# A change to a kernel

A Trainium2 kernel in raw Bass. Each change is traced through the code before it is run; then its result is given, and at the end why.

## The inputs

From the reference program:

~~~python
D_MODEL = 1024
BATCH = 1
SEQ = 512
DEPTH = 2
CHUNK = 64
Q_BLOCK = 128
DSA_Q_BLOCK = 64
ROPE_THETA = 10000.0
HEAD_DIM = 64
LN_EPS = 1e-5
DIFF_HEADS = 4
DIFF_V_DIM = 2 * HEAD_DIM
DSA_HEADS = 8
IDX_HEADS = 4
DSA_TOPK_MAX = 256
IDX_W_SCALE = (IDX_HEADS * HEAD_DIM) ** -0.5
FOX_HEADS = 8
N_BRANCH = 3
BRANCH_WIDTH = 512
N_EXPERTS = 32
N_GROUPS = 4
EXPERTS_PER_GROUP = N_EXPERTS // N_GROUPS
TOP_K = 2
D_EXPERT = 512
MOE_BLOCK = 128
DEEPNORM_ALPHA = (2 * DEPTH) ** 0.25
DEEPNORM_BETA = (8 * DEPTH) ** -0.25
DIFF_QK_WIDTH = DIFF_HEADS * 2 * HEAD_DIM
DIFF_V_WIDTH = DIFF_HEADS * DIFF_V_DIM
DSA_WIDTH = DSA_HEADS * HEAD_DIM
IDX_Q_WIDTH = IDX_HEADS * HEAD_DIM
FOX_WIDTH = FOX_HEADS * HEAD_DIM
IN_SPLITS = (DIFF_QK_WIDTH, DIFF_QK_WIDTH, DIFF_V_WIDTH,
             DSA_WIDTH, DSA_WIDTH, DSA_WIDTH,
             IDX_Q_WIDTH, HEAD_DIM, IDX_HEADS,
             FOX_WIDTH, FOX_WIDTH, FOX_WIDTH, FOX_HEADS,
             N_BRANCH * D_MODEL)
def setup_inputs(seed: int = 0) -> dict:
    key = jax.random.key(seed)
    ks = jax.random.split(key, 20)
    def nrm(k, shape, scale):
        return jax.random.normal(k, shape, jnp.float32) * scale
    x = nrm(ks[0], (BATCH, SEQ, D_MODEL), 1.0)
    offset = jax.random.randint(ks[1], (BATCH, 1), 0, SEQ, dtype=jnp.int32)
    positions = offset + jnp.arange(SEQ, dtype=jnp.int32)[None, :]
    return {
        'x': x,
        'positions': positions,
        'ln_in_g': 1.0 + nrm(ks[2], (D_MODEL,), 0.02),
        'ln_in_b': nrm(ks[3], (D_MODEL,), 0.02),
        'w_in': nrm(ks[4], (DEPTH, D_MODEL, IN_WIDTH), D_MODEL ** -0.5),
        'b_forget': 3.0 + nrm(ks[5], (DEPTH, FOX_HEADS), 0.5),
        'diff_lam': nrm(ks[6], (DEPTH, 4, HEAD_DIM), 0.1),
        'diff_norm_g': 1.0 + nrm(ks[7], (DEPTH, DIFF_V_DIM), 0.02),
        'w_br': nrm(ks[8], (DEPTH, N_BRANCH, BRANCH_WIDTH, D_MODEL),
                    BRANCH_WIDTH ** -0.5 * DEEPNORM_BETA),
        'w_o': nrm(ks[9], (DEPTH, D_MODEL, D_MODEL), D_MODEL ** -0.5 * DEEPNORM_BETA),
        'ln1_g': 1.0 + nrm(ks[10], (DEPTH, D_MODEL), 0.02),
        'ln1_b': nrm(ks[11], (DEPTH, D_MODEL), 0.02),
        'w_router': nrm(ks[12], (D_MODEL, N_EXPERTS), D_MODEL ** -0.5),
        'b_router': nrm(ks[13], (N_EXPERTS,), 0.01),
        'w_gate': nrm(ks[14], (DEPTH, N_EXPERTS, D_MODEL, D_EXPERT), D_MODEL ** -0.5),
        'w_up': nrm(ks[15], (DEPTH, N_EXPERTS, D_MODEL, D_EXPERT), D_MODEL ** -0.5),
        'w_down': nrm(ks[16], (DEPTH, N_EXPERTS, D_EXPERT, D_MODEL),
                      D_EXPERT ** -0.5 * DEEPNORM_BETA),
        'ln2_g': 1.0 + nrm(ks[17], (DEPTH, D_MODEL), 0.02),
        'ln2_b': nrm(ks[18], (DEPTH, D_MODEL), 0.02),
    }
def setup_inputs(seed=0):
    import zlib
    import numpy as np
    out = dict(_drawn_inputs(seed))
    spreads = {}
    factors = {'diff_norm_g': 3.552}
    for name, (base, spread) in spreads.items():
        noise = np.random.default_rng([zlib.crc32(name.encode()), seed]).standard_normal(out[name].shape)
        drawn = base * np.exp(spread * noise) if base else spread * noise
        out[name] = __import__('jax').numpy.asarray(drawn.astype(out[name].dtype))
    for name, factor in factors.items():
        out[name] = (out[name] * factor).astype(out[name].dtype)
    return out
~~~

## The kernel

This version passes the check below. Parts that the changes do not touch are left out, as marked.

~~~python
import math
from contextlib import ExitStack
import numpy as np
import concourse.bass as bass
from concourse import mybir
ALU = mybir.AluOpType
ACT = mybir.ActivationFunctionType
AX = mybir.AxisListType
F32 = mybir.dt.float32
BF16 = mybir.dt.bfloat16
I32 = mybir.dt.int32
F32R = mybir.dt.float32r
# ... lines 13 to 15 left out
NT = T // P
D = 1024
KD = D // P
# ... lines 19 to 34 left out
BW = 512
KB = BW // P
# ... lines 37 to 40 left out
BRANCHES = ("f", "d", "s")
WBR = dict(d=0, s=1, f=2)
PAIRS = 4
NSTEP = PAIRS * NT
NDUO = NSTEP // 2
Q_ORDER = (0, 3, 1, 2)
BR_AT = (3, 4, 5, 6)
# ... lines 48 to 52 left out
NTURN = NEXP // EPT
# ... lines 54 to 70 left out
UNIT = PIECE // 4
# ... lines 72 to 76 left out
    def __init__(self, book, name, sem, turns=NTURN):
        self.book, self.sem, self.turns = book, sem, turns
# ... lines 79 to 81 left out
        book.live[name] = self.n
    def tick(self, key=None, by=1):
        s = self.book.scope
        self.n[s] += by
        if key is not None:
            self.marks[key] = (s, self.n[s])
        return by
# ... lines 89 to 102 left out
    def at(self, key, l=0, i=NTURN - 1):
        s, n = self.marks.get(key, ("pre", 0))
        return self.value(s, n, l, i)
    def start(self, l=0, i=0):
        return self.value(self.book.scope if self.book.scope == "pair" else "layer", 0, l, i)
# ... lines 108 to 111 left out
        self.totals, self.marks, self.live, self.where, self.scope = {}, {}, {}, {}, "pre"
# ... lines 113 to 119 left out
        self.full = Signal(book, f"bank{b}", full)
        self.read = read
def trunk(nc, book, ins, out):
# ... lines 123 to 128 left out
    with ExitStack() as ctx:
# ... lines 130 to 134 left out
        bank = [Bank(book, b, ps[:, b, :], ctx.enter_context(nc.semaphore(f"bank{b}_full")),
                     ctx.enter_context(nc.semaphore(f"bank{b}_read"))) for b in range(8)]
# ... lines 137 to 164 left out
        br = sb("br", [P, NEXP])
# ... lines 166 to 173 left out
        rstd = sb("rstd", [P, NT])
        with nc.sbuf_tensor("scr_r", [P, 18176], F32R) as scr_r:
            pass
        scr = sb("scr", [P, 18176])
# ... lines 178 to 209 left out
        ln_params = {key: (at[:, 0:D], at[:, D:2 * D]) for key, at in ln_at.items()}
# ... lines 211 to 289 left out
        h_ready = signal("h_ready")
# ... lines 291 to 307 left out
        y_ready = signal("y_ready")
# ... lines 309 to 312 left out
        wo_ready = signal("wo_ready")
# ... lines 314 to 357 left out
        units = [(name, q) for name in pieces if name[1:] != "br" and name[:2] != "wo" and name != "fv"
# ... lines 359 to 399 left out
        def wait_unit_used(eng, name, q, l):
# ... lines 401 to 403 left out
            else:
                b = book.where.get(key, 0)
                eng.wait_ge(bank[b].full.sem, bank[b].full.at(key, l))
        last_reader = {"wo0": ("m", NT - 1, 0), "wo1": ("m", NT - 1, 1)}
        for b in BRANCHES:
# ... lines 409 to 411 left out
        piece_no = {p_: n for n, p_ in enumerate(PIECES)}
# ... lines 413 to 418 left out
        def heads_of(part, br, n):
            head = part[:, n // NT, :]
            if br == "d":
                return head[:, tok(tile_of(n))]
# ... lines 423 to 429 stand in the diff
            return (4, 6, 0, 2)[t] + half
        def h_bank(key, t, half):
            return 2 * (t % 2) + half if key == "ln1" else c_bank(t, half)
        def width(t):
# ... lines 434 to 438 left out
        def tok(t):
            return slice(t * P, (t + 1) * P)
        def two(q):
            return slice(2 * q * P, 2 * (q + 1) * P)
        def half_rows(q):
            return slice(64 * q, 64 * q + 64)
        with nc.Block() as block:
# ... lines 446 to 456 left out
            def alone(eng):
                eng.sem_inc(idle, 1)
# ... lines 459 to 475 left out
            def _(sp):
# ... lines 477 to 509 left out
                with sp.Fori(0, DEPTH) as l:
                    book.scope = "layer"
                    one = bass.ds(l, 1)
                    def multiplied(key, i=NTURN - 1):
                        b = book.where.get(key, 0)
                        sp.wait_ge(bank[b].full.sem, bank[b].full.at(key, l, i))
                        alone(sp)
                    def released(name):
                        if name in last_reader:
                            multiplied(last_reader[name])
                        elif name == "fv":
                            b = c_bank(NT - 1, 0)
                            sp.wait_ge(bank[b].full.sem, bank[b].full.start(l))
# ... lines 523 to 526 left out
                    for n, name in enumerate(pieces):
# ... lines 528 to 530 left out
                        if n == MRING:
                            sp.wait_ge(h_ready.sem, h_ready.start(l))
# ... lines 533 to 586 left out
                    def gate_up_quarters(e, landed):
# ... lines 588 to 590 left out
                        for q in range(4):
                            cut = slice(q * UNIT, (q + 1) * UNIT)
# ... lines 593 to 620 left out
                    for q in range(4):
                        cut = slice(q * UNIT, (q + 1) * UNIT)
                        sp.dma_start(down_s[:, cut], w_down[one, last].rearrange("o q p c -> p (o q c)")[:, cut]).then_inc(
# ... lines 624 to 647 left out
                    with sp.If(l < DEPTH - 1):
                        index_weights(slice(DEPTH - 1, DEPTH), "idx next")
                    multiplied(("c", 0, 1))
                book.scope = "post"
                for t in range(NT):
                    sp.wait_ge(h_ready.sem, h_ready.at(("ln2", t), DEPTH - 1))
# ... lines 654 to 658 left out
            def _(pe):
                mm = nc.tensor.matmul
                turn = {"pj": 0}
                def free(b, l=0, i=0):
                    pe.wait_ge(bank[b].read, bank[b].full.now(l, i))
                def filled(ins, b, key):
                    book.where[key] = b
                    ins.then_inc(bank[b].full.sem, bank[b].full.tick(key))
# ... lines 667 to 674 stand in the diff
                            kd = 4 * half + k
                            ins = nc.tensor.transpose(bank[b].t[:, k * P:(k + 1) * P],
                                                      h[:, t, kd * P:(kd + 1) * P], ident)
                        filled(ins, b, (key, t, half))
                def split_product(out, a, b, first, last):
                    mm(out, a[0], b[1], start=first, stop=False)
                    mm(out, a[1], b[0], start=False, stop=False)
                    return mm(out, a[0], b[0], start=False, stop=last)
                def unit(name, q, l):
                    pe.wait_ge(lo_ready.sem, lo_ready.start(l) - 1 + q if unit_no[name, q] < 2 else lo_ready.at((name, q), l))
                    parts = [unit_part(part, name, q) for part in (w_hi, w_lo)]
                    return lambda k, c=slice(None): [part[:, k, c] for part in parts]
                def hT(k, c=slice(None)):
                    return hT_hi[:, k, c], hT_lo[:, k, c]
                def values_ahead(key, t, l=0, turn_in=None):
                    pe.wait_ge(hT_ready.sem, hT_ready.at((key, t), l))
                    b = c_bank(t, 0)
                    free(b, l)
                    for k in range(KD):
# ... lines 694 to 697 left out
                        cut = slice(k % 2 * BW, (k % 2 + 1) * BW)
                        ins = split_product(bank[b].t, hT(k, tok(t)), (fv_hi(k // 2)[:, cut], fv_lo(k // 2)[:, cut]),
                                            k == 0, k == KD - 1)
                    filled(ins, b, ("fv", key, t))
                def project(key, l, name, q, b=None):
                    if b is None:
                        b = turn["pj"] % 4
                        turn["pj"] += 1
                    w = unit(name, q, l)
                    free(b, l)
                    for k in range(KD):
                        ins = split_product(bank[b].t, w(k), hT(k), k == 0, k == KD - 1)
                    filled(ins, b, key)
# ... lines 711 to 717 stand in the diff
                    turn["pj"] += 1
                    free(b, l)
                    for k in range(KD):
                        ins = split_product(bank[b].t[0:KEY_W, :], w(k), hT(k), k == 0, k == KD - 1)
                    filled(ins, b, "ik")
                    for q, key in ((1, "iq0"), (2, "iq1")):
                        project(key, l, "idx", q)
                    project(("fq", 0), l, "fq", 0, 4)
                    pe.wait_ge(roped.sem, roped.at("iq1", l))
                    for t in range(1, NT):
                        if t == 2:
                            pe.wait_ge(iwT_ready.sem, iwT_ready.at("iwT", l))
                            alone(pe)
                            free(6, l)
# ... lines 732 to 736 left out
                        for hd in range(IDX_H):
                            free(hd, l)
                            rows = slice(HD * (hd % 2), HD * (hd % 2) + HD)
# ... lines 740 to 743 left out
                def queries_keys_values(br, l):
                    for what in "qk":
                        name = br + what
                        projected([(name, n) for n in range(KB)], l, name, int(what == "q"))
# ... lines 748 to 750 left out
                    first = turn["pj"]
                    turn["pj"] += NT
                    for q in range(4):
                        w = unit(name, q, l)
                        for t in range(NT):
                            b = (first + t) % 4 if t < 2 else (5, 7)[t % 2]
                            if q == 0:
                                free(b, l)
# ... lines 759 to 763 left out
                            ins.then_inc(unit_used.sem, unit_used.tick((name, q)))
                def attention(br, l):
                    if br == "f":
                        pe.wait_ge(cum_ready.sem, cum_ready.at("cum", l))
                    else:
# ... lines 769 to 780 stand in the diff
                                free(2 * (n % 2) + j, l)
                        for n in duo:
                            p, t = n // NT, tile_of(n)
                            for j in range(2):
                                rows = slice(HD * j, HD * j + HD)
# ... lines 786 to 825 left out
                    def values(n):
                        p, t = n // NT, tile_of(n)
                        b = o_bank(br, n)
                        cut = slice(n % 2 * P, (n % 2 + 1) * P)
# ... lines 830 to 847 left out
                        elif n % 2:
                            filled(ins, b, ("o", br, n))
                            bank[b].full.marks["o", br, n - 1] = bank[b].full.marks["o", br, n]
                            book.where["o", br, n - 1] = b
                    def turn_normed(n):
                        b = o_bank(br, n)
                        free(b, l)
                        filled(nc.tensor.transpose(bank[b].t[:, 0:P], onorm[n % 2], ident), b, ("on", n))
                    def between(m, part):
                        if m < NDUO:
                            gate_half(2 * m + part)
                        else:
                            for c in (2 * part, 2 * part + 1):
                                widen(br, c, range(KB - 1), l)
                    for m in range(NDUO + 1):
                        now, before, normed = ((2 * m - k, 2 * m - k + 1) for k in (0, 2, 4))
                        if m < NDUO:
                            scores(now)
                        for part in range(2):
                            if m >= 1:
                                turn_probs(before[part])
                            if part and br == "d" and m >= 2:
# ... lines 870 to 886 stand in the diff
                    cut = slice(c * P, (c + 1) * P)
                    for k in parts:
                        b = br_bank(br, c)
                        if k == 0:
                            free(b, l)
                        if c == 0 and k == 0:
                            pe.wait_ge(wbr_ready.sem, wbr_ready.at((br, KB - 1), l))
                            for n in ((NSTEP - NT - 2, NSTEP - NT - 1) if br == "d" else (NSTEP - NT - 1,)):
                                heads_rounded(br, n, l)
                        if c == 0 and k == KB - 1:
                            for n in ((NSTEP - 2, NSTEP - 1) if br == "d" else (NSTEP - 1,)):
                                heads_rounded(br, n, l)
                        ins = split_product(bank[b].t, (wbr_hi(k)[:, cut], wbr_lo(br, k)[:, cut]),
                                            (oT_hi[:, k, :], oT_lo[:, k, :]), k == 0, k == KB - 1)
                    if KB - 1 in parts:
                        filled(ins, b, ("br", br, c))
                def gated_output(br, l):
                    for c in range(4):
                        widen(br, c, (KB - 1,), l)
                    for c in range(4, KD):
                        widen(br, c, range(KB) if br_bank(br, c) < 4 else (KB - 1,), l)
                def output(l):
# ... lines 909 to 926 stand in the diff
                    free(4, l)
                    for t in range(NT - 1):
                        if t:
                            turned(t, l)
# ... lines 931 to 935 left out
                    in_sbuf(4, "router before", l)
                    alone(pe)
                    free(6, l)
# ... lines 939 to 943 left out
                    transpose_tile("ln1", NT - 1, l)
# ... lines 945 to 1018 left out
                def expert_turn(l, i):
                    def piece_landed(e, m):
                        s, n = expert_slot(e, m), piece_no[e, m]
                        pe.wait_ge(land[s].sem, land[s].at(("first", SLOT_ORDER.index(s)), l) + 16 * CUTS_AFTER_FIRST[n])
# ... lines 1023 to 1100 left out
                for b in range(4, 8):
                    pe.sem_inc(bank[b].full.sem, bank[b].full.tick())
                    pe.sem_inc(bank[b].read, 1)
                pe.sem_inc(over_y.sem, over_y.tick())
                count_blocks(pe)
                with pe.Fori(0, DEPTH) as l:
# ... lines 1107 to 1119 left out
                    for b in range(8):
                        pe.wait_ge(bank[b].read, bank[b].full.now(l))
# ... lines 1122 to 1135 left out
            def _(act):
                rope_n = [0]
                split = [0]
                def filled(b, key, l=0, i=NTURN - 1):
                    act.wait_ge(bank[b].full.sem, bank[b].full.at(key, l, i))
                def in_sbuf(b, key, l=0, i=NTURN - 1):
                    act.wait_ge(bank[b].read, bank[b].full.at(key, l, i))
                def copy(dst, b, src, scale=1.0):
                    nc.scalar.activation(dst, src, ACT.Copy, scale=scale).then_inc(bank[b].read, 1)
# ... lines 1145 to 1152 left out
                def split_to(last, l):
                    while split[0] <= unit_no[last]:
                        name, q = units[split[0]]
                        s = in_slot[name]
                        act.wait_ge(land[s].sem, land[s].start(l) if name == "idx" else land[s].at(name, l))
                        if split[0] >= 2:
                            wait_unit_used(act, *units[split[0] - 2], l)
                        nc.scalar.activation(unit_part(w_hi, name, q), raw_unit(name, q), ACT.Copy).then_inc(
                            hi_ready.sem, hi_ready.tick((name, q)))
                        split[0] += 1
# ... lines 1163 to 1179 left out
                def take_z(key, l, scale=1.0, after=None):
# ... lines 1181 to 1191 left out
                    ins.then_inc(bank[b].read, 1)
                def take_keys(l):
                    r = rope_n[0]
                    rope_n[0] += 1
                    b = book.where.get("ik", 0)
# ... lines 1197 to 1204 left out
                def plain(key, dst, l, sc):
                    b = book.where.get(key, 0)
# ... lines 1207 to 1211 left out
                    act.wait_ge(ffe_ready.sem, ffe_ready.at("ffe", l))
                    nc.scalar.activation(ffe, ffe, ACT.Exp).then_inc(act_seq.sem, act_seq.tick("ffe"))
                def logarithm(l):
                    act.wait_ge(act_seq.sem, act_seq.at("ffe", l))
# ... lines 1216 to 1221 stand in the diff
                    for what in "qk":
                        for n in range(KB):
                            key = (br + what, n)
                            if key != ("fk", KB - 1):
                                split_to(units[unit_no[key] + 2], l)
                            sc = SCALE if what == "q" else 1.0
                            if br == "f":
                                if key != ("fq", 0):
                                    plain(key, (qT if what == "q" else kT)[:, n, :], l, sc)
                                split_to(units[unit_no[key] + 2], l)
# ... lines 1232 to 1237 left out
                    split_to((br + "g0", 0), l)
                    for t in range(NT if br != "f" else 0):
                        b = book.where.get((br + "v", t), 0)
# ... lines 1241 to 1245 left out
                    act.wait_ge(land[s].sem, land[s].at(br + "br", l))
# ... lines 1247 to 1251 left out
                def attention(br, l):
                    first = unit_no[br + "g0", 0]
                    def exps(n):
# ... lines 1255 to 1259 left out
                        for j in range(2):
                            b = 2 * (n % 2) + j
                            nc.scalar.activation(pbuf[:, n % 2, j, 0:W], bank[b].t[:, 0:W], ACT.Exp,
                                                 bias=neg_max[n % 2][:, j:j + 1],
                                                 accum_out=psum_row[n % 2][:, j:j + 1]).then_inc(bank[b].read, 1)
# ... lines 1265 to 1350 left out
                with act.Fori(0, DEPTH) as l:
                    book.scope = "layer"
                    rope_n[0] = 0
                    act.wait_ge(h_ready.sem, h_ready.start(l))
# ... lines 1355 to 1362 left out
                    for t in range(1, NT):
                        for hd in range(IDX_H):
# ... lines 1365 to 1367 left out
                            nc.scalar.activation(relu[m % 2][:, 0:width(t)], bank[hd].t[:, 0:width(t)],
                                                 ACT.Relu).then_inc(bank[hd].read, 1)
# ... lines 1370 to 1374 left out
                    for t in range(NT):
# ... lines 1376 to 1379 left out
                        if t == NT - 2:
# ... lines 1381 to 1384 left out
                            nc.scalar.activation(aff[:, 0:NT - 1, :], bank[6].t[:, 0:(NT - 1) * NEXP].rearrange(
                                "p (t e) -> p t e", e=NEXP), ACT.Sigmoid).then_inc(bank[6].read, 1)
# ... lines 1387 to 1429 left out
            def _(dve):
# ... lines 1431 to 1435 left out
                def filled(b, key, l=0, i=NTURN - 1):
                    dve.wait_ge(bank[b].full.sem, bank[b].full.at(key, l, i))
                def in_sbuf(b, key, l=0, i=NTURN - 1):
                    dve.wait_ge(bank[b].read, bank[b].full.at(key, l, i))
                def split_to(last, l):
                    while split[0] <= unit_no[last]:
                        name, q = units[split[0]]
                        dve.wait_ge(hi_ready.sem, hi_ready.at((name, q), l))
                        V.tensor_tensor(unit_part(w_lo, name, q), raw_unit(name, q),
                                        unit_part(w_hi, name, q).bitcast(F32), ALU.subtract).then_inc(
                            lo_ready.sem, lo_ready.tick((name, q)))
                        split[0] += 1
                def take_hT(key, t, l):
                    for half in range(2):
# ... lines 1450 to 1452 left out
                        V.tensor_tensor(hT_lo[:, dst[0], dst[1]], bank[b].t.rearrange("p (k c) -> p k c", c=P),
                                        hT_hi[:, dst[0], dst[1]].bitcast(F32), ALU.subtract).then_inc(bank[b].read, 1)
                    dve.wait_ge(bank[b].read, bank[b].full.at((key, t, 1), l))
                    dve.wait_ge(bank[b - 1].read, bank[b - 1].full.at((key, t, 0), l))
# ... lines 1457 to 1473 left out
                def moments_done(key, t, l):
# ... lines 1475 to 1479 left out
                    V.tensor_scalar(lameps[:, t:t + 1], moments[:, t, 1:2], EPS, None, ALU.add).then_inc(
                        moments_ready.sem, moments_ready.tick((key, t)))
                def normalise(key, t, l):
                    if t == 0:
                        landed = dict(ln0=ln0_land, ln1=ln_land, ln2=ln2_land)[key]
                        dve.wait_ge(landed.sem, landed.at(key, l))
                    if key == "ln2":
                        for half in range(2):
                            b, cut = c_bank(t, half), slice(half * 512, (half + 1) * 512)
                            V.scalar_tensor_tensor(h[:, t, cut], bank[b].t, moments[:, t, 0:1], ln_params[key][0][:, cut],
                                                   ALU.subtract, ALU.mult).then_inc(bank[b].read, 1)
                        for half in range(2):
                            in_sbuf(c_bank(t, half), ("c", t, half), l)
                    else:
# ... lines 1494 to 1501 stand in the diff
                        half_stats(t, 0)
                    for t in range(NT):
                        mixer_half(t, 1, l)
                        half_stats(t, 1)
                        moments_done("ln1", t, l)
                        normalise("ln1", t, l)
# ... lines 1508 to 1541 left out
                def rope(r, key, src_key, dst, l):
# ... lines 1543 to 1550 left out
                    V.tensor_tensor(dst, r1, r2, ALU.add).then_inc(roped.sem, roped.tick(("n", r)))
# ... lines 1552 to 1602 left out
                def attention(br, l):
                    first = unit_no[br + "g0", 0]
# ... lines 1605 to 1611 left out
                    def normalise(n):
# ... lines 1613 to 1619 left out
                        if br == "d":
                            link(V.tensor_tensor(rcl[n % 2], r[:, 1:2], neg_lam, ALU.mult), l)
                            link(V.tensor_scalar(pb[1], pb[1], rcl[n % 2], None, ALU.mult), l)
                            V.scalar_tensor_tensor(pb[0], pb[0], r[:, 0:1], pb[1], ALU.mult, ALU.add).then_inc(
# ... lines 1624 to 1628 left out
                    def take_probs(n):
# ... lines 1630 to 1633 left out
                        V.tensor_copy(ptb[:, n % 2, 512:512 + W], bank[5].t[:, 0:W]).then_inc(bank[5].read, 1)
                    def head_norm(n):
# ... lines 1636 to 1638 left out
                        V.scalar_tensor_tensor(onorm[n % 2], bank[b].t[:, 0:P], rms[n % 2], norm_g[:, :], ALU.mult,
                                               ALU.mult).then_inc(bank[b].read, 1)
                    def low_heads(m):
                        b = o_bank(br, m)
                        dve.wait_ge(o_rounded.sem, o_rounded.at((br, m), l))
                        V.tensor_tensor(heads_of(oT_lo, br, m), o_cols(br, m, b), heads_of(oT_hi, br, m).bitcast(F32),
                                        ALU.subtract).then_inc(bank[b].read, 1)
                    def low_branch_weight(k):
                        dve.wait_ge(wbr_rounded.sem, wbr_rounded.at((br, k), l))
                        V.tensor_tensor(wbr_lo(br, k), wbr_raw(br, k), wbr_hi(k).bitcast(F32), ALU.subtract).then_inc(
                            wbr_ready.sem, wbr_ready.tick((br, k)))
                    for m in range(NDUO + 2):
                        now, before, done = ((2 * m - k, 2 * m - k + 1) for k in (0, 2, 4))
                        for part in range(2):
                            if m < NDUO:
                                row_max(now[part])
                            if part == 0 and br != "d" and 1 <= m < NDUO + 1:
                                take_probs(before[0])
                            if part == 0 and br == "s" and m == NDUO:
# ... lines 1658 to 1661 left out
                        if m < NDUO:
                            normalise(now[0])
                        if br != "d" and 1 <= m < NDUO + 1:
                            take_probs(before[1])
                        if m >= 2:
                            for n in done if br == "d" else done[1:]:
                                low_heads(n)
# ... lines 1669 to 1680 stand in the diff
                    dve.wait_ge(wo_rounded.sem, wo_rounded.at((half, k), l))
                    V.tensor_tensor(wo_lo(half, k), wo_raw(half, k), wo_hi(half, k).bitcast(F32),
                                    ALU.subtract).then_inc(wo_ready.sem, wo_ready.tick((half, k)))
                def last_sum(br, l):
                    def low(c):
                        dve.wait_ge(y_rounded.sem, y_rounded.at(c, l))
                        V.tensor_tensor(y_lo[:, c], by_tile(y_sum), y_hi[:, c].bitcast(F32),
                                        ALU.subtract).then_inc(y_ready.sem, y_ready.tick(("y", c)))
                    for c in range(KD):
                        b = br_bank(br, c)
                        dve.wait_ge(gate_ready.sem, gate_ready.at((br, c), l))
                        filled(b, ("br", br, c), l)
                        V.tensor_tensor(by_tile(last_prod), gate[:, c], by_tile(bank[b].t), ALU.mult).then_inc(bank[b].read, 1)
                        if c:
                            low(c - 1)
                            dve.wait_ge(y_ready.sem, y_ready.at(("y", c - 1), l))
                        in_sbuf(b, ("br", br, c), l)
                        V.tensor_tensor(by_tile(y_sum), yT[:, c], by_tile(last_prod), ALU.add).then_inc(
                            y_summed.sem, y_summed.tick(c))
                        dve.wait_ge(y_summed.sem, y_summed.now(l))
                    low(KD - 1)
                    for k in range(KD):
                        low_weight(1, k, l)
                def gated_sum(br, l):
                    first = unit_no[br + "g0", 0]
                    for c in range(KD):
                        b = c % 4
                        if br == "f":
                            pick_keys(l, 20 + c, 21 + c)
                        dve.wait_ge(gate_ready.sem, gate_ready.at((br, c), l))
                        filled(b, ("br", br, c), l)
                        dst = yT[:, c] if br == BRANCHES[0] else by_tile(prod)
                        V.tensor_tensor(dst, gate[:, c], by_tile(bank[b].t), ALU.mult).then_inc(bank[b].read, 1)
                        in_sbuf(b, ("br", br, c), l)
                        if br != BRANCHES[0]:
                            V.tensor_tensor(yT[:, c], yT[:, c], by_tile(prod), ALU.add).then_inc(
                                y_ready.sem, y_ready.tick("y"))
                            dve.wait_ge(y_ready.sem, y_ready.now(l))
                        if c in (3, 5):
                            split_to(units[first + KD + c // 2], l)
                def mixer_half(t, half, l):
                    filled(4 + t, ("m", t, half), l)
                    hh = h[:, t, half * 512:(half + 1) * 512]
                    V.scalar_tensor_tensor(hh, hh, ALPHA, bank[4 + t].t, ALU.mult, ALU.add).then_inc(
                        bank[4 + t].read, 1)
                    in_sbuf(4 + t, ("m", t, half), l)
                def route(l):
# ... lines 1728 to 1731 left out
                    def choose(a, b):
# ... lines 1733 to 1764 left out
                        V.tensor_tensor(both[:, a:b], hot[:, 0, a:b], hot[:, 1, a:b], ALU.add).then_inc(
# ... lines 1766 to 1781 left out
                    V.tensor_scalar(ovc, bank[5].t[:, P:P + NEXP], -0.5 - 0.5 * C, 1.0 / C, ALU.add, ALU.mult).then_inc(
# ... lines 1783 to 1787 left out
                    V.scalar_tensor_tensor(first_idx, bank[4].t[:, 0:1], half_less, first_empty, ALU.add, ALU.add).then_inc(
# ... lines 1789 to 1834 left out
                def indices(l):
# ... lines 1836 to 1839 left out
                    V.scalar_tensor_tensor(y_at, at, half_less, empty, ALU.add, ALU.add).then_inc(bank[5].read, 1)
                    in_sbuf(5, "places", l)
                    V.tensor_tensor(x_idx, y_at, second, ALU.add).then_inc(index_ready.sem, index_ready.tick("x"))
# ... lines 1843 to 1856 left out
                with dve.Fori(0, DEPTH) as l:
# ... lines 1858 to 1860 left out
                    for r, (key, dst) in enumerate((("ik", ikT), ("iq0", iqT[:, 0, :]), ("iq1", iqT[:, 1, :]))):
                        split_to(units[r + 2], l)
                        rope(r, key, key, dst, l)
                        if key == "iq0":
# ... lines 1865 to 1867 left out
                            V.tensor_scalar(ffx, bank[b_iw].t[FFT:FFT + 8, :], b_f[FFT:FFT + 8, 0:1], None,
                                            ALU.add).then_inc(bank[b_iw].read, 1)
                    filled(6, "iw", l)
                    V.tensor_copy(iw[:, :, :], bank[6].t[:, 0:NT * IDX_H].rearrange("p (t c) -> p t c", c=IDX_H)).then_inc(
                        bank[6].read, 1)
                    in_sbuf(6, "iw", l)
                    index_scores(l)
                    for m in range(8):
                        split_to(units[unit_no["fq", 2] + m], l)
                        if m == 0:
# ... lines 1878 to 1880 left out
                            V.tensor_reduce(lamw[:, 2:4], pairs[:, :, 0, :], AX.X, ALU.add).then_inc(
                                lam_prod.sem, lam_prod.tick("lam"))
                            forget_parts(l)
                        if m == 3:
                            forget_sums(l)
                            split_to(units[unit_no["fq", 2] + m + 1], l)
                            lambdas(l)
                        pick_keys(l, 3 * m // 2, 3 * (m + 1) // 2)
# ... lines 1889 to 1894 stand in the diff
                                    rope(r, (br_ + what, n), (br_ + what, n), dst[:, n, :], l)
                                    r += 1
                                    m = (28 if br_ == "d" else 40) + n + (0 if what == "q" else KB)
                                    pick_keys(l, m, m + 1)
                            for n, unit in enumerate(((br_ + "v", 2), (br_ + "v", 3), (br_ + "g0", 0), (br_ + "g0", 1))):
                                if br_ == "d":
                                    pick_keys(l, 36 + n, 37 + n)
                                split_to(unit, l)
                        attention(br_, l)
                        if br_ == BRANCHES[-1]:
                            last_sum(br_, l)
                        else:
                            gated_sum(br_, l)
                    mixer_norm(l)
                    route(l)
                    def rows(e, i=0):
                        n = e % 2
                        filled(n, ("x", e), l, i)
                        V.tensor_copy(xT[n], bank[n].t.rearrange("p (k c) -> p k c", c=C)).then_inc(bank[n].read, 1)
# ... lines 1914 to 1916 left out
                    with dve.Fori(0, NTURN) as i:
                        book.scope = "pair"
                        def hidden(e):
# ... lines 1920 to 1922 left out
                            V.tensor_tensor(hid[n], act_g[n], bank[b].t[C:2 * C, :], ALU.mult).then_inc(bank[b].read, 1)
# ... lines 1924 to 1956 left out
            def _(pool):
# ... lines 1958 to 1961 left out
                def inverse_root(key, t, l):
                        pool.wait_ge(moments_ready.sem, moments_ready.at((key, t), l))
                        alone(pool)
                        G.tensor_tensor(rstd[:, t:t + 1], lameps[:, t:t + 1], m_half, ALU.pow).then_inc(
# ... lines 1966 to 2018 left out
                with pool.Fori(0, DEPTH) as l:
                    book.scope = "layer"
                    for n in range(NSTEP):
                        pool.wait_ge(ssq_ready.sem, ssq_ready.at(n, l))
                        alone(pool)
                        G.tensor_scalar(rms_t[n % 2], ssq[n % 2], 1.0 / P, EPS, ALU.mult, ALU.add).then_inc(
# ... lines 2025 to 2029 left out
                    for n in (NSTEP - 2, NSTEP - 1):
                        b = o_bank("s", n)
                        pool.wait_ge(bank[b].full.sem, bank[b].full.at(("o", "s", n), l))
                        alone(pool)
                    norm_params("ln1", ln1_g, ln1_b, l)
                    for t in range(NT):
                        inverse_root("ln1", t, l)
                        pool.wait_ge(h_ready.sem, h_ready.at(("ln1", t), l))
# ... lines 2038 to 2042 left out
                    pool.wait_ge(bank[4].read, bank[4].full.at("first", l))
# ... lines 2044 to 2048 left out
                    with pool.Fori(0, NTURN) as i:
                        book.scope = "pair"
                        def next_rows(e):
                            full = bank[e % 2].full
                            pool.wait_ge(full.sem, full.at(("x", e), l, i) if e else full.start(l, i))
                            alone(pool)
                            gather_rows(e % 2, xin_land[e % 2], "x", x_idx[:, e + 2:e + 3])
                        def store(e):
                            n = e % 2
                            pool.wait_ge(bank[6 + n].read, bank[6 + n].full.at(("y", e), l, i))
# ... lines 2059 to 2072 left out
                    pool.wait_ge(bank[0].full.sem, bank[0].full.at(("x", EPT - 2), l))
# ... lines 2074 to 2122 left out
    book = Book()
# ... lines 2124 to 2133 left out
~~~

## The check

Each version is built for the chip and then run in the instruction-level simulator with its race detector on. The run must end, and the outputs must be finite and agree with the reference within bounds. A version can fail by a data race, a semaphore race, a deadlock, NaN or inf, wrong values, a read of memory that it has not written, or a refusal by the build. The simulator fills memory that was never written with NaN and refuses most reads of bytes that still belong to an earlier tile.

## Change 1, to the kernel above

~~~diff
--- before.py
+++ after.py
@@ -423,7 +423,7 @@
             one, two_ = tile_of(n - 1), tile_of(n)
             return head.rearrange("p (n t) -> p n t", n=NT)[:, one:two_ + 1:two_ - one, :]
         def br_bank(br, c):
-            return 6 if (br, c) == (BRANCHES[-1], 4) else c % 4
+            return 6 if br != BRANCHES[0] and c == 4 else c % 4
         def pt_bank(br, j):
             return 4 if br == "d" else 4 + j
         def c_bank(t, half):
@@ -667,8 +667,10 @@
                 def in_sbuf(b, key, l=0, i=NTURN - 1):
                     pe.wait_ge(bank[b].read, bank[b].full.at(key, l, i))
                 def transpose_tile(key, t, l=0):
-                    pe.wait_ge(h_ready.sem, h_ready.at((key, t), l))
+                    pe.wait_ge(h_ready.sem, h_ready.at((key, t, 0) if (key, t) == ("ln1", NT - 1) else (key, t), l))
                     for half in range(2):
+                        if half and (key, t) == ("ln1", NT - 1):
+                            pe.wait_ge(h_ready.sem, h_ready.at((key, t), l))
                         b = h_bank(key, t, half)
                         free(b, l)
                         for k in range(4):
@@ -711,7 +713,7 @@
                 def projected(keys, l, name, first=0):
                     for n, key in enumerate(keys):
                         if n >= first:
-                            project(key, l, name, n)
+                            project(key, l, name, n, 5 if key == ("fk", KB - 1) else None)
                 def index_logits(l):
                     w = unit("idx", 0, l)
                     b = turn["pj"] % 4
@@ -769,12 +771,13 @@
                         pe.wait_ge(roped.sem, roped.at((br + "k", KB - 1), l))
                     if br == "s":
                         pe.wait_ge(keep_ready.sem, keep_ready.at("keep", l))
-                    for t in range(NT):
-                        if br == "f":
-                            b = c_bank(t, 0)
-                            pe.wait_ge(bank[b].read, bank[b].full.start(l))
-                        else:
-                            in_sbuf(book.where[(br + "v", t)], (br + "v", t), l)
+                    def values_in_sbuf():
+                        for t in range(NT):
+                            if br == "f":
+                                b = c_bank(t, 0)
+                                pe.wait_ge(bank[b].read, bank[b].full.start(l))
+                            else:
+                                in_sbuf(book.where[(br + "v", t)], (br + "v", t), l)
                     def scores(duo):
                         for n in duo:
                             for j in range(2):
@@ -870,17 +873,19 @@
                                 for n in normed:
                                     turn_normed(n)
                             between(m, part)
+                        if m == 1:
+                            values_in_sbuf()
                         if m >= 1:
                             for n in before:
                                 values(n)
                     if br != "s":
                         after = BRANCHES[BRANCHES.index(br) + 1] + "q"
                         project((after, 0), l, after, 0, 4)
-                    else:
-                        widen(br, 4, range(KB - 1), l)
                     if br == "d":
                         for n in (NSTEP - 2, NSTEP - 1):
                             turn_normed(n)
+                    if br != "f":
+                        widen(br, 4, range(KB - 1), l)
                 def heads_rounded(br, n, l):
                     in_sbuf(o_bank(br, n), ("on", n) if br == "d" else ("o", br, n), l)
                 def widen(br, c, parts, l):
@@ -909,18 +914,26 @@
                     def product(t, half, k):
                         return split_product(bank[4 + t].t, (y_hi[:, k, t, :], y_lo[:, k, t, :]),
                                              (wo_hi(half, k), wo_lo(half, k)), k == 0, k == KD - 1)
+                    def products(t, half, blocks):
+                        if blocks[0] == 0:
+                            free(4 + t, l)
+                        for k in blocks:
+                            if t == 0:
+                                pe.wait_ge(wo_ready.sem, wo_ready.at((half, k), l))
+                                alone(pe)
+                            if t == 0 and half == 0:
+                                pe.wait_ge(y_ready.sem, y_ready.at(("y", k), l))
+                                alone(pe)
+                            ins = product(t, half, k)
+                        if blocks[-1] == KD - 1:
+                            filled(ins, 4 + t, ("m", t, half))
+                    for blocks in (range(KD - 2), range(KD - 2, KD)):
+                        for t in range(2):
+                            products(t, 0, blocks)
                     for half in range(2):
                         for t in range(NT):
-                            free(4 + t, l)
-                            for k in range(KD):
-                                if t == 0:
-                                    pe.wait_ge(wo_ready.sem, wo_ready.at((half, k), l))
-                                    alone(pe)
-                                if t == 0 and half == 0:
-                                    pe.wait_ge(y_ready.sem, y_ready.at(("y", k), l))
-                                    alone(pe)
-                                ins = product(t, half, k)
-                            filled(ins, 4 + t, ("m", t, half))
+                            if half or t >= 2:
+                                products(t, half, range(KD))
                             if half and t >= 2:
                                 transpose_tile("ln1", t - 2, l)
                     transpose_tile("ln1", NT - 2, l)
@@ -1216,6 +1229,7 @@
                     nc.scalar.activation(ffe, ffe, ACT.Ln, bias=1.0).then_inc(ffl_ready.sem, ffl_ready.tick("ffl"))
                 def take_projections(br, l):
                     if br != "f":
+                        split_to((br + "q", 3), l)
                         for c in (KD - 2, KD - 1):
                             before = BRANCHES[BRANCHES.index(br) - 1]
                             in_sbuf(c % 4, ("br", before, c), l)
@@ -1494,8 +1508,11 @@
                         link(V.scalar_tensor_tensor(h[:, t, :], h[:, t, :], moments[:, t, 0:1], ln_params[key][0],
                                                     ALU.subtract, ALU.mult), l)
                     dve.wait_ge(rstd_ready.sem, rstd_ready.at((key, t), l))
-                    V.scalar_tensor_tensor(h[:, t, :], h[:, t, :], rstd[:, t:t + 1], ln_params[key][1],
-                                           ALU.mult, ALU.add).then_inc(h_ready.sem, h_ready.tick((key, t)))
+                    cuts = [slice(0, 512), slice(512, D)] if (key, t) == ("ln1", NT - 1) else [slice(0, D)]
+                    for n, cut in enumerate(cuts):
+                        V.scalar_tensor_tensor(h[:, t, cut], h[:, t, cut], rstd[:, t:t + 1], ln_params[key][1][:, cut],
+                                               ALU.mult, ALU.add).then_inc(
+                            h_ready.sem, h_ready.tick((key, t) if n == len(cuts) - 1 else (key, t, 0)))
                 def mixer_norm(l):
                     for t in range(NT):
                         mixer_half(t, 0, l)
@@ -1669,12 +1686,16 @@
                         if br == "s" and m == NDUO:
                             for k in (6, 7):
                                 low_weight(0, k, l)
-                        if 1 <= m < NDUO:
+                        if m - 1 == BR_AT[-1]:
+                            low_branch_weight(KB - 1)
+                        elif 1 <= m:
                             split_to(units[first + min(m + 1, KD - 1 if br == "s" else KD)], l)
                         if m < NDUO:
                             normalise(now[1])
-                        if m - 1 in BR_AT:
+                        if m - 1 in BR_AT[:-1]:
                             low_branch_weight(BR_AT.index(m - 1))
+                        if m == NDUO - 1:
+                            split_to(units[first + (KD - 1 if br == "s" else KD)], l)
                         if br == "f" and m < NDUO:
                             pick_keys(l, 12 + m, 13 + m)
                 def low_weight(half, k, l):
@@ -1889,6 +1910,7 @@
                     r = 3
                     for br_ in BRANCHES:
                         if br_ != "f":
+                            split_to((br_ + "q", 3), l)
                             for what, dst in (("q", qT), ("k", kT)):
                                 for n in range(KB):
                                     split_to(units[unit_no[br_ + what, n] + 2], l)
~~~

### Trace

1. Hunks in order.
- `br_bank`: chunk 4 of branches `d` and `s` goes to bank 6; before, only `s` did.
- `transpose_tile`: for `("ln1", 3)`, half 0 waits on a new mark `(key, t, 0)` of `h_ready`, half 1 on `(key, t)`.
- `projected`: `("fk", 3)` uses bank 5 and does not advance `turn["pj"]`.
- `attention` (PE): the value waits become `values_in_sbuf()`, called at m = 1.
- End of `attention`: `widen(br, 4, range(KB - 1), l)` now also runs for `d`, after the last `turn_normed`.
- `output`: the half-0 products of tiles 0 and 1 are split into k = 0..5 and k = 6..7, on banks 4 and 5.
- ACT `take_projections`: an earlier `split_to((br + "q", 3), l)`.
- DVE `normalise`: the last `ln1` tile is written in two cuts, with two `h_ready` increments.
- DVE `attention`: splits and low branch weights are moved.
- DVE branch loop: an earlier `split_to((br_ + "q", 3), l)`.

2. `br_bank` by hand. `BRANCHES = ("f", "d", "s")`, so `BRANCHES[0]` is `f`. For c = 4: `f` gives 0, `d` now gives 6 (formerly 0), `s` gives 6. Other c give c % 4. On PE, `widen` takes `b = br_bank(br, c)`, does `free(b, l)` at k = 0, and ends with `filled(ins, b, ("br", br, c))`. For `d`, c = 4 the fill therefore increments `bank[6].full` and records the mark there.

3. Who reads that fill? Branch `s` goes to `last_sum`, which uses `b = br_bank(br, c)`: bank 6, consistent. Branches `f` and `d` go to `gated_sum`, since the DVE loop picks `last_sum` only for `BRANCHES[-1]`. `gated_sum` is printed in full, no hunk touches it, and it has `b = c % 4`. For `d`:
- c = 0: PE bank 0, DVE bank 0.
- c = 3: PE bank 3, DVE bank 3.
- c = 4: PE bank 6, DVE bank 0.
- c = 7: PE bank 3, DVE bank 3.
So the two engines disagree at c = 4 only.

4. What does the DVE do at c = 4? `filled(0, ("br", "d", 4), l)` calls `bank[0].full.at(key)`. Marks belong to one Signal, and bank 0's holds no such key any more, so `self.marks.get(key, ("pre", 0))` gives the default and not the fill of chunk 4. The multiply then reads `bank[0].t`, which still holds chunk 0 of `d` or something newer, and increments `bank[0].read`. The value put into `yT[:, 4]` is wrong as well.

5. Consequence on bank 6. The `d`, c = 4 fill added 1 to `bank[6].full` per layer, and its only printed consumer increments bank 0 instead. PE's `free` is `pe.wait_ge(bank[b].read, bank[b].full.now(l, i))`, which demands as many reads as fills. The next reuse is at the latest `widen("s", 4, range(KB - 1), l)` at the end of `attention("s")`, whose k = 0 does `free(6, l)`. Some left-out use of bank 6, through `o_bank` for instance, may meet it earlier. The read count stays one short. Could another reader make up the count? The printed readers of bank 6 (`"iw"`, the `Sigmoid` of router logits and `c_bank(1, 0)` among them) each belong to their own fills. PE is in order here, so it stops, and the DVE, waiting for `s` chunks, stops behind it.

6. Consequence on bank 0. Does anything order the c = 4 read of bank 0 against PE's next write there? After `gated_output("d")`, PE projects `sq` 1 to 3 through `turn["pj"] % 4`. A left-out line sets `turn["pj"]` back to 0 after each branch's `gated_output`. Then `sq` 1 lands in bank 0. Its `free(0)` needs only the read of `d` chunk 0. Its weights need the split made after c = 3, and PE's c = 7 needs the read of c = 3; neither covers c = 4. So PE's write and the DVE's read of bank 0 are unordered, a possible race under the PSUM warning in the Trainium skill's page "PSUM — Partial Sum Buffer" that the chip does not arbitrate such accesses. The surplus `bank[0].read` increment also lets a later wait on bank 0 be met by the wrong reader.

7. `h_ready` cuts. `(ln1, 3, 0)` gets the first increment, `(ln1, 3)` the second, both from the DVE in order. `transpose_tile` half 0 reads kd 0..3, columns 0..511, the first cut; half 1 reads the rest. The pool's `("ln1", t)` wait uses the final mark. This closes at `(key, t) if n == len(cuts) - 1 else (key, t, 0)`.

8. `("fk", 3)` in bank 5: `project` does `free(5, l)` and records `book.where`; the readers `plain` and `rope` take the bank from there, although `rope`'s lookup is left out. For `f` the consumer is `plain`, with `b = book.where.get(key, 0)`. No fault is visible.

9. `values_in_sbuf()` runs at m = 1 before the first `values(n)`, which is the first use of the value tiles in PE order. It closes on the line `if m == 1:` placed ahead of `values`.

10. `output`: tiles 0 and 1 do k = 0..5 and then 6..7, on separate banks. `free` comes only with `blocks[0] == 0`, `filled` only with k = 7. Two accumulation groups open at once are in different banks, 4 and 5, so by that same PSUM page the first flag of one does not clear the other. Tile 0 precedes tile 1 in each block range, so its `wo_ready` and `y_ready` waits cover tile 1. This holds.

11. DVE splits: at m = 7, `m - 1` is 6, `BR_AT[-1]`, so `low_branch_weight(3)` replaces that split, and the split to `first + KD` (or `KD - 1`) follows when m = NDUO - 1 = 7. NDUO is 4·4/2 = 8. At m = 8 and 9 the `elif` splits to an already reached index, a no-op. `low_branch_weight` takes 0, 1, 2 at m = 4, 5, 6 and 3 at m = 7, so each runs once. The early `split_to((br + "q", 3))` stands on both ACT and DVE; its slot waits are partly in left-out lines.

12. Weighing. The mismatch between `br_bank("d", 4)` = 6 and `b = c % 4` in `gated_sum` is certain. It leaves bank 6 one read short on every schedule, so PE should stand for ever at a `free(6)` during branch `s` of layer 0. The unordered bank 0 read in step 6 comes earlier in time and could be reported first by the race detector; wrong `yT` values follow only if the run ended. The certain fault ranks first: a hang is expected, with a data race as the main alternative.

Verdict before the run: it deadlocks (chance of passing: 3 in 100).

### Result

The version failed with a data race.

~~~text
RaceCondition: Single-core race (core 0)
READ(scr) without proper synchronization with prior op WRITE(scr) which is DVE instruction #452, but this READ is only synchronized with DVE instructions through #450.
Prior Instruction I-11819 : DVE TensorTensor wait:S[bank0_full]>=0 out=[dt.float32@scr_set+13312:[[18176, 128], [1, 512]]] in=[dt.float32@ring_set+12800:[[16384, 128], [1024, 4], [1, 128]], dt.float32@ps_set:[[4096, 128], [1, 512]]] op=AluOpType.mult  update:S[bank0_read]++1
Current Instruction I-11821 : DVE TensorTensor wait:S[bank0_read]>=0 out=[dt.float32@scr_set+6656:[[18176, 128], [1024, 4], [1, 128]]] in=[dt.float32@scr_set+6656:[[18176, 128], [1024, 4], [1, 128]], dt.float32@scr_set+13312:[[18176, 128], [1, 512]]] op=AluOpType.add  update:S[y_ready]++1
~~~

## Trying a fix

Steps 3 and 4 found this fault. At c = 4 of `d` the DVE looks in bank 0, so `bank0_full>=0` and `bank0_read>=0` wait for nothing. I-11821, adding `prod` from scr+13312, is synchronised only through #450, while I-11819, #452, wrote it.

~~~diff
--- before.py
+++ after.py
@@ -1726,5 +1726,5 @@
                     first = unit_no[br + "g0", 0]
                     for c in range(KD):
-                        b = c % 4
+                        b = br_bank(br, c)
                         if br == "f":
                             pick_keys(l, 20 + c, 21 + c)
~~~

With `br_bank` in `gated_sum`, the DVE waits for the fill of bank 6, multiplies from it and increments its read count; `in_sbuf` then orders `prod` before the addition. Bank 6 gets one read for its one fill, and branch `f` keeps its banks. The remaining risk is a second fault in left-out lines: another use of bank 6, or the earlier splits and the moved low branch weights. The printed order shows none, so a pass is likelier. Chance of passing: 77 in 100.

The patched version passed the check.

The run confirms the cause and the one-line patch; the patched version was not run on a chip. It cures the fault and gives up neither an overlap nor a part of the change. The passing run covers the other hunks only together. `in_sbuf(c % 4, ("br", before, c), l)` in the ACT's `take_projections` is right only because c is 6 or 7 there; `br_bank(before, c)` would keep it right.

## Why change 1 failed

PE and DVE must name the same bank for a chunk, because a mark belongs to one bank's Signal. Before the change `br_bank("d", 4)` was 0, so the mark stood where `c % 4` looked, and `in_sbuf(b, ("br", br, c), l)` held the add until the multiply had written `by_tile(prod)`.

A chip would be harmed too. The Trainium skill's page "VectorE: DVE Perf Modes" states that the DRAIN does not make a same-engine read-after-write safe. Apart from that, the multiply takes bank 0 in place of bank 6, so chunk 4 of `yT` would be wrong (not run).

The trace in hindsight. Steps 3 and 4 found the mismatch and the default mark, but step 4 applied the default only to `filled(0, ("br", "d", 4), l)`. It did not carry it into the next wait, `in_sbuf(b, ("br", br, c), l)`, which looks up the same key in the same Signal. The printed pair of lines, multiply into `by_tile(prod)` then add from it, shows a DVE read-after-write with an empty wait between.

Step 6 looked for a race only between PE and DVE on bank 0, which is not the reported pair. Step 12 then ranked the hang at `free(6)` first. The unordered add is just as certain and comes in branch `d`, before PE's `widen("s", 4, range(KB - 1), l)` could stop.

The failing run shows neither the hang of step 5 nor the PE race of step 6. The patched version has neither cause, since the DVE there reads bank 6 and increments `bank[6].read`.

To carry over. When a change moves a fill to another bank, check each consumer's bank formula. Where a missing mark defaults to 0, follow every wait on that key, including the one that orders two instructions of the same engine.
